# A change to a kernel

A Trainium2 kernel in Tile. Each change is traced through the code before it is run; then its result is given, and at the end why.

## The inputs

From the reference program:

~~~python
D_MODEL = 1024
BATCH = 1
SEQ = 512
DEPTH = 2
DN_HEADS = 8
DN_HEAD_DIM = 128
DN_WIDTH = DN_HEADS * DN_HEAD_DIM
DN_CONV = 4
DN_CHUNK = 64
DA_HEADS = 12
DA_HEAD_DIM = 64
DA_WIDTH = DA_HEADS * DA_HEAD_DIM
DA_PATTERNS = ((128, 1), (512, 4), (2048, 16))
DA_BLOCK = 128
ALIBI_MAX_EXP = 8.0
D_FF = 2816
MACARON_WEIGHT = 0.5
NORM_EPS = 1e-6
N_ADA = 9
IN_SPLITS = (3 * DN_WIDTH, DN_WIDTH, DN_HEADS, DN_HEADS,
             DA_WIDTH, DA_WIDTH, DA_WIDTH, D_MODEL, D_MODEL)
IN_COLS = 3 * DN_WIDTH + DN_WIDTH + 2 * DN_HEADS + 3 * DA_WIDTH + 2 * D_MODEL
kernel_name = "hybrid_deltanet_dilated_attn_macaron_adaln"
_drawn_inputs = setup_inputs
def setup_inputs(seed: int = 0) -> dict:
    key = jax.random.key(seed)
    ks = jax.random.split(key, 24)
    f32 = jnp.float32
    D = D_MODEL
    def nrm(k, shape, scale):
        return jax.random.normal(k, shape, f32) * scale
    x = nrm(ks[0], (BATCH, SEQ, D), 1.0)
    c = nrm(ks[1], (BATCH, D), 1.0)
    ada_w = nrm(ks[2], (DEPTH, D, N_ADA * D), 0.5 * D ** -0.5)
    ada_b = nrm(ks[3], (DEPTH, N_ADA * D), 0.02)
    ln_ffn1 = 1.0 + nrm(ks[4], (DEPTH, D), 0.02)
    ln_mix = 1.0 + nrm(ks[5], (DEPTH, D), 0.02)
    ln_ffn2 = 1.0 + nrm(ks[6], (DEPTH, D), 0.02)
    ffn1_wg = nrm(ks[7], (DEPTH, D, D_FF), D ** -0.5)
    ffn1_wu = nrm(ks[8], (DEPTH, D, D_FF), D ** -0.5)
    ffn1_wd = nrm(ks[9], (DEPTH, D_FF, D), D_FF ** -0.5)
    w_in = nrm(ks[10], (DEPTH, D, IN_COLS), D ** -0.5)
    conv_w = nrm(ks[11], (DEPTH, DN_CONV, 3 * DN_WIDTH), DN_CONV ** -0.5)
    a_log = jnp.log(jax.random.uniform(ks[12], (DEPTH, DN_HEADS), f32, 1.0, 16.0))
    dt = jnp.exp(jax.random.uniform(ks[13], (DEPTH, DN_HEADS), f32,
                                    math.log(1e-3), math.log(1e-1)))
    dt_bias = dt + jnp.log(-jnp.expm1(-dt))
    dn_norm = 1.0 + nrm(ks[14], (DEPTH, DN_HEAD_DIM), 0.02)
    w_a = nrm(ks[15], (DEPTH, DN_WIDTH, D), DN_WIDTH ** -0.5)
    w_b = nrm(ks[16], (DEPTH, DA_WIDTH, D), DA_WIDTH ** -0.5)
    w_o = nrm(ks[17], (DEPTH, D, D), D ** -0.5)
    ffn2_wg = nrm(ks[18], (DEPTH, D, D_FF), D ** -0.5)
    ffn2_wu = nrm(ks[19], (DEPTH, D, D_FF), D ** -0.5)
    ffn2_wd = nrm(ks[20], (DEPTH, D_FF, D), D_FF ** -0.5)
    final_norm = 1.0 + nrm(ks[21], (D,), 0.02)
    return {"x": x, "c": c, "ada_w": ada_w, "ada_b": ada_b,
            "ln_ffn1": ln_ffn1, "ln_mix": ln_mix, "ln_ffn2": ln_ffn2,
            "ffn1_wg": ffn1_wg, "ffn1_wu": ffn1_wu, "ffn1_wd": ffn1_wd,
            "w_in": w_in, "conv_w": conv_w, "a_log": a_log, "dt_bias": dt_bias,
            "dn_norm": dn_norm, "w_a": w_a, "w_b": w_b, "w_o": w_o,
            "ffn2_wg": ffn2_wg, "ffn2_wu": ffn2_wu, "ffn2_wd": ffn2_wd,
            "final_norm": final_norm}
def setup_inputs(seed=0):
    import zlib
    import numpy as np
    out = dict(_drawn_inputs(seed))
    spreads = {}
    factors = {'ln_ffn1': 8.0, 'ln_mix': 8.0, 'ln_ffn2': 8.0, 'dn_norm': 8.0, 'final_norm': 2.75}
    for name, (base, spread) in spreads.items():
        noise = np.random.default_rng([zlib.crc32(name.encode()), seed]).standard_normal(out[name].shape)
        drawn = base * np.exp(spread * noise) if base else spread * noise
        out[name] = __import__('jax').numpy.asarray(drawn.astype(out[name].dtype))
    for name, factor in factors.items():
        out[name] = (out[name] * factor).astype(out[name].dtype)
    return out
~~~

## The kernel

This version passes the check below. Parts that the changes do not touch are left out, as marked.

~~~python
import math
from contextlib import ExitStack
import concourse.bass as bass
import concourse.tile as tile
from concourse import mybir
from concourse._compat import with_exitstack
F32 = mybir.dt.float32
F32R = mybir.dt.float32r
BF = mybir.dt.bfloat16
I32 = mybir.dt.int32
AF = mybir.ActivationFunctionType
OP = mybir.AluOpType
# ... lines 13 to 15 left out
L = 2
D = 1024
S = 512
NF = 8
FF = 22
# ... lines 21 to 27 stand in the diff
T_GA = 51
T_GB = 59
MIX = ([("head", i) for i in range(4)] + [("pair", 0), ("pair", 1), ("head", 4), ("pair", 2), ("head", 5),
                                          ("pair", 3), ("head", 6), ("pair", 4), ("head", 7), ("pair", 5)])
def ffn_order():
    seq = []
    gu = list(range(FF))
    nxt = 0
    for ci, (lo, hi) in enumerate(CHUNKS):
        ahead = min(hi + 1, FF)
# ... lines 38 to 43 left out
def trunk(ctx: ExitStack, tc: tile.TileContext, x, c, ada_w, ada_b, ln, w_gu, w_dn, w_in, conv_w,
# ... lines 45 to 47 left out
    const = ctx.enter_context(tc.tile_pool(name="const", bufs=1))
    wp = ctx.enter_context(tc.tile_pool(name="wp", bufs=1))
    bigp = ctx.enter_context(tc.tile_pool(name="bigp", bufs=NBIG))
    dnp = ctx.enter_context(tc.tile_pool(name="dnp", bufs=1))
# ... lines 52 to 58 left out
    def big(s, shape=(128, 512), dt=F32):
        return bigp.tile(list(shape), dt, name=nm(s), tag="big")
    def bank(s, shape=(128, 512)):
        return psp.tile(list(shape), F32, name=nm(s), tag="ps")
    def small(s, shape, dt=F32, bufs=2):
        return sp.tile(list(shape), dt, name=nm(s), tag=s, bufs=bufs)
    V, A, P, T = nc.vector, nc.scalar, nc.gpsimd, nc.tensor
    cm = const.tile([128, 4, 128], F32, name="cm")
    triu, after, ident, onesm = (cm[:, i, :] for i in range(4))
    caT = [big("ca") for i in range(2)]
    h = [big("h") for k in range(NF)]
    lnt = const.tile([128, 3 * L, NF], F32, name="lnt")
    fin = const.tile([128, NF], F32, name="fin")
    adab = const.tile([128, L, 72], F32, name="adab")
    mod = const.tile([128, L, 72], F32, name="mod")
    acc2 = const.tile([128, L, 72, 2], F32, name="acc2")
    cw = const.tile([128, L, 24, 4], F32, name="cw")
    dnn = const.tile([128, L], F32, name="dnn")
    alog = const.tile([128, L, DH], F32, name="alog")
    dtb = const.tile([128, L, DH], F32, name="dtb")
# ... lines 79 to 96 stand in the diff
            if q[0][1] > 1:
                q[0][1] -= 1
                return
# ... lines 100 to 103 left out
            except StopIteration:
                q.pop(0)
    def run(lane, gen):
        lanes[lane].append([gen, 1])
    def tick():
# ... lines 109 to 116 stand in the diff
    for l in range(L):
        for f in range(2):
            if f == 1:
                units.append((("in", l, T_BA), w_in[l, T_BA], 8))
# ... lines 121 to 135 left out
            for kind, i in ffn_order():
                if kind == "gu":
                    for gu in range(2):
                        units.append((("gu", l, f, i, gu), w_gu[l, f, i, gu], 8))
                else:
                    lo, hi = CHUNKS[i]
# ... lines 142 to 148 stand in the diff
        n = st["load"]
        if n >= len(units):
            return
        key, src, nk = units[n]
        r = wp.tile([128, nk, 128], F32, name=nm("wr"), tag="wr", bufs=NRAW)
# ... lines 154 to 156 left out
    def w_split():
# ... lines 158 to 160 left out
        nk = units[n][2]
        r = raws.pop(n)
        parts = []
        for k0 in range(0, nk, 4):
            m = min(4, nk - k0)
            wh, wl = big("wh", (128, m, 128), F32R), big("wl", (128, m, 128), F32R)
            A.activation(out=wh, in_=r[:, k0:k0 + m], func=AF.Copy)
            V.tensor_tensor(out=wl, in0=r[:, k0:k0 + m], in1=wh.bitcast(F32), op=OP.subtract)
            parts.append((wh, wl))
        splits[n] = [(parts[k // 4][0][:, k % 4, :], parts[k // 4][1][:, k % 4, :]) for k in range(nk)]
        st["split"] += 1
        w_load()
    def w_get(key, ahead=AHEAD):
        n = st["use"]
        assert units[n][0] == key, (units[n][0], key)
        while st["split"] <= min(n + ahead, len(units) - 1):
            w_split()
        st["use"] += 1
        return splits.pop(n)
    Q = 4
    def mm_list(lst):
        for i, (ps, lhsT, rhs, start, stop) in enumerate(lst):
            T.matmul(ps, lhsT=lhsT, rhs=rhs, start=start, stop=stop)
            if i % Q == Q - 1:
                tick()
    def passes(w, xs, ks, sl=slice(0, S)):
        return ([(w[k][0], xs[k][0][:, sl]) for k in ks] + [(w[k][1], xs[k][0][:, sl]) for k in ks]
                + [(w[k][0], xs[k][1][:, sl]) for k in ks])
    def dense(key, xs):
        w = w_get(key)
        ps = bank("mm")
        lst = passes(w, xs, range(len(xs)))
        mm_list([(ps, a, b, i == 0, i == len(lst) - 1) for i, (a, b) in enumerate(lst)])
        return ps
    def dense_late(keys, xs):
        ws = [w_get(k_, ahead=len(keys) - 1 - i) for i, k_ in enumerate(keys)]
        pss = [bank("mm") for _ in keys]
        n = len(xs) - 1
        for w, ps in zip(ws, pss):
            lst = passes(w, xs, range(n))
            mm_list([(ps, a, b, i == 0, False) for i, (a, b) in enumerate(lst)])
        for w, ps in zip(ws, pss):
            lst = passes(w, xs, [n])
            mm_list([(ps, a, b, False, i == 2) for i, (a, b) in enumerate(lst)])
        return pss
    ada_seq = []
    for l in range(L):
# ... lines 208 to 211 left out
        for g in (3, 6):
            for k in range(8):
                cols += [8 * (g + 1) + k, 8 * g + k]
            cols += list(range(8 * (g + 2), 8 * (g + 3)))
        ada_seq += [(l, c_, i) for c_ in cols for i in range(2)]
# ... lines 217 to 234 stand in the diff
        V.scalar_tensor_tensor(out=j, in0=r, scalar=1.0, in1=caT[i], op0=OP.mult, op1=OP.mult,
                               accum_out=acc2[:, l, col, i:i + 1])
        ada["pos"] += 1
    def ada_tick():
        if ada["rate"] <= 0 or ada["pos"] >= ada["stop"]:
            return
        ada["cnt"] += ada["rate"]
# ... lines 242 to 317 stand in the diff
    def split(y, s):
        hi, lo = big(s + "h", dt=F32R), big(s + "l", dt=F32R)
# ... lines 320 to 331 stand in the diff
                pg = pss.pop(0) if pss else dense(("gu", l, f, i, 0), us)
                t = big("t")
                A.activation(out=t, in_=pg, func=AF.Tanh, scale=0.5)
                g2 = big("g2")
                V.scalar_tensor_tensor(out=g2, in0=t, scalar=1.0, in1=pg, op0=OP.add, op1=OP.mult)
                pu = pss.pop(0) if pss else dense(("gu", l, f, i, 1), us)
                y = big("ay")
                V.tensor_tensor(out=y, in0=g2, in1=pu, op=OP.mult)
                act[i] = split(y, "a")
            else:
                if gt is None:
                    g_ = ada_need(l, 6 * f + 2)
                    gt = small("gt", [128, NF])
                    V.tensor_scalar(out=gt, in0=g_, scalar1=0.25, scalar2=None, op0=OP.mult)
                lo, hi = CHUNKS[i]
# ... lines 347 to 353 stand in the diff
                        pd = [dense(("dn", l, f, i, o), xs)]
                    for p in pd:
                        V.scalar_tensor_tensor(out=h[o], in0=p, scalar=gt[:, o:o + 1], in1=h[o],
                                               op0=OP.mult, op1=OP.add)
                        if last:
# ... lines 359 to 365 stand in the diff
            ba = big("ba")
            A.activation(out=ba, in_=pba, func=AF.Copy)
            yield
            pt = bank("bat", [128, NT, 16])
# ... lines 370 to 408 left out
            neg = small("neg", [128, NT, DH])
            V.tensor_scalar(out=neg, in0=ex[:, 0], scalar1=-1.0, scalar2=None, op0=OP.mult)
            sc.update(beta=beta, g=g, eg=ex[:, 0], ed=ex[:, 1], el=ex[:, 2], neg=neg)
        def qkv(kind, hh, ps):
            base = {"q": 0, "k": 8, "v": 16}[kind]
# ... lines 414 to 447 stand in the diff
            P.tensor_scalar(out=ss, in0=ss, scalar1=4 * EPS, scalar2=None, op0=OP.add)
            r = rsqrt_small(P, ss, 2 * NT, "hr")
            cc = small("cc", [128, NT])
            P.tensor_tensor(out=cc, in0=r[:, :NT], in1=r[:, :NT], op=OP.mult)
            P.tensor_tensor(out=cc, in0=cc, in1=sc["beta"][:, :, hh], op=OP.mult)
            ced = small("ced", [128, NT])
            P.tensor_tensor(out=ced, in0=cc, in1=sc["ed"][:, :, hh], op=OP.mult)
            ri = small("ri", [128, NT])
            P.tensor_tensor(out=ri, in0=ss[:, :NT], in1=r[:, :NT], op=OP.mult)
            P.tensor_scalar(out=ri, in0=ri, scalar1=0.5, scalar2=None, op0=OP.mult)
# ... lines 458 to 485 stand in the diff
                                    in_=MT[32 * b:32 * b + 32, 4 * i:4 * i + 4, 32 * b:32 * b + 32])
            pq2 = bank("pq2", [128, NT, 128])
# ... lines 488 to 494 stand in the diff
        def inverse(MT, X, W, ds_m):
            bt = dnp.tile([64, 32, 32], F32, name=nm("bt"), tag="bt")
            R = dnp.tile([64, 32, 32], F32, name=nm("R"), tag="R")
            nc.gpsimd.dma_start(out=bt.rearrange("p j i -> p (j i)"),
                                in_=ds_m.rearrange("b g j i -> (b g) (j i)"))
            P.memset(R, 0.0)
# ... lines 501 to 509 stand in the diff
                tv = tmp[:, :n * m].rearrange("p (a b) -> p a b", b=m)
# ... lines 511 to 518 stand in the diff
                ds_ = drp.tile([4, 16, 32, 32], F32, name=nm("ds"), tag="ds2")
                nc.gpsimd.dma_start(out=ds_.rearrange("b g j i -> (b g) (j i)"),
                                    in_=src.rearrange("p j i -> p (j i)"))
                for b in range(4):
# ... lines 523 to 540 stand in the diff
                    T.matmul(p1[s + 32:s + 64, g, :], lhsT=W[s + 32:s + 64, g, s + 32:s + 64],
                             rhs=Y[s + 32:s + 64, g, :], start=True, stop=True)
            yield
            for g in range(16):
                for s in (0, 64):
                    T.matmul(p2[s:s + 32, g, :], lhsT=Y[s + 32:s + 64, g, :],
                             rhs=W[s + 32:s + 64, g, s + 32:s + 64], start=True, stop=True)
            yield
            for s in (0, 64):
# ... lines 550 to 556 stand in the diff
                for g in range(8):
                    T.matmul(py[64:128, g, :], lhsT=MT[0:64, 8 * q + g, 64:128], rhs=X[0:64, 8 * q + g, :],
                             start=True, stop=True)
                yield
                Y = big("Y2", (128, 8, 64))
# ... lines 562 to 568 stand in the diff
                    T.matmul(pw[0:64, g, :], lhsT=Ys[q][64:128, g, :], rhs=W[64:128, 8 * q + g, 64:128],
                             start=True, stop=True)
                yield
                (A.activation(out=W[0:64, 8 * q:8 * q + 8, 64:128], in_=pw[0:64], func=AF.Copy, scale=-1.0)
# ... lines 573 to 579 stand in the diff
            for t in range(NT):
                tt = slice(128 * t, 128 * t + 128)
                if t:
# ... lines 583 to 589 stand in the diff
                                               in1=hd["vt", hh][:, t, :], op0=OP.mult, op1=OP.add)
# ... lines 591 to 597 stand in the diff
                             rhs=R[:, i, :] if t else hd["vt", hh][:, t, :], start=True, stop=True)
                if t:
                    o = big("o", (128, 4, 128))
# ... lines 601 to 610 stand in the diff
                        T.matmul(pst[:, i, :], lhsT=hd["kt", hh][:, t, :], rhs=w[:, i, :], start=True, stop=True)
                    yield
                    new = big("st", (128, 4, 128))
                    if t == 0:
                        A.activation(out=new, in_=pst, func=AF.Copy)
                    else:
                        for i, hh in enumerate(heads):
                            V.scalar_tensor_tensor(out=new[:, i, :], in0=st_[:, i, :],
                                                   scalar=sc["el"][:, t, hh:hh + 1], in1=pst[:, i, :],
                                                   op0=OP.mult, op1=OP.add)
                    st_ = new
# ... lines 622 to 628 stand in the diff
                    o = big("o", (128, 4, 128))
                    A.activation(out=o, in_=po2, func=AF.Copy)
                hd["o", heads[0], t] = o
                sq = big("osq", (128, 4, 128))
                A.activation(out=sq, in_=o, func=AF.Square)
                if t == 0:
                    hd["ss", heads[0]] = small("oss", [128, 4, NT])
                V.tensor_reduce(out=hd["ss", heads[0]][:, :, t], in_=sq, axis=AX.X, op=OP.add)
            yield
            h0 = heads[0]
            rq = small("rqs", [128, 4, NT])
            for i, hh in enumerate(heads):
                P.tensor_copy(out=rq[:, i, :], in_=hd["rq", hh])
            ss = hd["ss", h0]
            P.tensor_tensor(out=ss, in0=ss, in1=rq, op=OP.mult)
# ... lines 644 to 657 left out
        def post(heads):
            if heads[0] == 0:
                for t in range(NT):
# ... lines 661 to 668 stand in the diff
                    T.transpose(pt[:, t, :], hd["o", heads[0], t][:, i, :], ident)
                yield
                y = big("oy")
                V.scalar_tensor_tensor(out=y, in0=pt.rearrange("p a b -> p (a b)"), scalar=dnh[:, :],
                                       in1=hd["z", hh], op0=OP.mult, op1=OP.mult)
                hd["oa", hh] = split(y, "oa")
                yield
        def attn():
            items = [(p, qt, a) for p in range(6) for qt in range(NT) for a in range(2)]
            N = len(items)
            pr, it = {}, {}
            for i in range(N + 4):
                if 3 <= i < N + 3:
                    x = it[i - 3]
                    x["PT"] = big("PT", (128, NT, 128))
                    n_ = items[i - 3][1] + 1
# ... lines 685 to 689 left out
                    V.tensor_tensor_reduce(out=sn[:, :n], in0=ps[:, :n], in1=pr[p]["al"][a][:, 512 - n:],
                                           op0=OP.add, op1=OP.min, scale=-0.125, scalar=3.0e38, accum_out=mx)
# ... lines 692 to 715 left out
                if i < N:
                    p, qt, a = items[i]
                    if (qt, a) == (0, 0):
# ... lines 719 to 728 stand in the diff
                        r["v"] = big("avt", (128, NT, 128))
                        A.activation(out=r["v"], in_=pv, func=AF.Copy)
# ... lines 731 to 733 left out
                    ps = bank("as")
                    T.matmul(ps[:, :n], lhsT=hd["aq", p][64 * a:64 * a + 64, qt * 128:n],
# ... lines 736 to 745 stand in the diff
        grp = {}
        for kind, i in MIX:
            if kind == "head":
                if i % 4 == 0:
                    grp = dict(MT=dnp.tile([128, 16, 128], F32, name=nm("MT"), tag="MT"),
                               X=dnp.tile([128, 16, 64], F32, name=nm("X"), tag="X"),
                               W=dnp.tile([128, 16, 128], F32, name=nm("W"), tag="W"),
# ... lines 753 to 764 stand in the diff
                    A.activation(out=s, in_=ps, func=AF.Copy)
                    hd[kd, i] = s
# ... lines 767 to 774 left out
        drain("at")
# ... lines 776 to 779 left out
        for o in range(8):
            ps = dense(("in", l, 24 + o), us)
            t = big("zt")
            A.activation(out=t, in_=ps, func=AF.Tanh, scale=0.5)
# ... lines 784 to 797 stand in the diff
            ps = dense(("a", l, o), oas)
            V.scalar_tensor_tensor(out=ga[o], in0=ga[o], scalar=1.0, in1=ps, op0=OP.add, op1=OP.mult)
            V.tensor_tensor(out=ga[o], in0=ga[o], in1=sg[o], op=OP.add)
            ms.append(split(ga[o], "m"))
        g_ = ada_need(l, 5)
        gt = small("gt", [128, NF])
        V.tensor_scalar(out=gt, in0=g_, scalar1=0.5, scalar2=None, op0=OP.mult)
        for k in range(NF):
# ... lines 806 to 834 stand in the diff
    import concourse.bacc as _bacc
    from concourse.bass_utils import run_bass_kernel_spmd as _run
# ... lines 837 to 840 left out
    def cols(w):
        l_, k_, m_ = w.shape
# ... lines 843 to 855 left out
    gu = np.empty((L, 2, FF, 2, 128, D), f32)
# ... lines 857 to 868 left out
    for n_ in ("w_a", "w_b", "w_o"):
# ... lines 870 to 874 left out
    mult = ((dist <= 128).astype(int) + (dist % 4 == 0) + (dist % 16 == 0)) * (dist >= 0)
# ... lines 876 to 884 left out
    for name, a in arrays.items():
        a = np.ascontiguousarray(a)
        feed[f"in_{name}_dram"] = a
        args.append(nc.dram_tensor(f"in_{name}_dram", a.shape, mybir.dt.from_np(a.dtype), kind="ExternalInput").ap())
    args.append(nc.dram_tensor("out_0_dram", (NF, 128, S), F32, kind="ExternalOutput").ap())
# ... lines 890 to 897 left out
~~~

## The check

Each version is built for the chip and then run in the instruction-level simulator with its race detector on. The run must end, and the outputs must be finite and agree with the reference within bounds. A version can fail by a data race, a semaphore race, a deadlock, NaN or inf, wrong values, a read of memory that it has not written, or a refusal by the build. The simulator fills memory that was never written with NaN and refuses most reads of bytes that still belong to an earlier tile. Tile gives a tile its slot at its first write; tiles of one tag take their slots in the order in which the code first writes them, while other ready work may be reordered; a deadlock over slots is found when the kernel is built. The race detector takes semaphore waits and drains, with what follows from them, as order. Queue order serves between TensorE's matmuls and transposes, except in the row-tile case below; on another engine it does not order a compute instruction's write after an earlier compute instruction's read, whatever the distance. It also counts as data races, when nothing orders them, two engines on one PSUM bank and 32-partition quadrant, reads included; two matmuls from different row tiles of one tiling mode into one bank and quadrant; and two Pool instructions in which different Q7 cores both read or both write the same 16 partitions, the cores being counted from each operand's start partition. A wait on an engine's compute instruction covers its earlier compute instructions. Most reads of SBUF or PSUM bytes last written under another tensor's name are refused, padding included.

## Change 1, to the kernel above

~~~diff
--- before.py
+++ after.py
@@ -21,7 +21,7 @@
 NT = 4
 DH = 8
 EPS = 1e-6
-NBIG = 77
+NBIG = 75
 CHUNKS = ((0, 8), (8, 16), (16, 22))
 T_BA = 32
 T_DA = 33
@@ -79,18 +79,14 @@
     for i in range(2):
         nc.sync.dma_start(out=caT[i], in_=bass.AP(tensor=c.tensor, offset=c.offset + 512 * i,
                                                   ap=[[0, 128], [1, 512]]))
-    nc.gpsimd.dma_start(out=adab, in_=ada_b)
-    nc.gpsimd.dma_start(out=lnt, in_=ln)
-    nc.gpsimd.dma_start(out=cm, in_=cmask)
     for k in range(NF):
         nc.sync.dma_start(out=h[k], in_=x[k])
-    nc.gpsimd.dma_start(out=fin, in_=final_norm)
-    nc.gpsimd.dma_start(out=cw, in_=conv_w)
-    nc.gpsimd.dma_start(out=dnn, in_=dn_norm)
+    for t_, s_ in ((cm, cmask), (adab, ada_b), (lnt, ln), (fin, final_norm), (cw, conv_w), (dnn, dn_norm)):
+        nc.gpsimd.dma_start(out=t_, in_=s_)
     for t_, s_ in ((alog, a_log), (dtb, dt_bias)):
         nc.gpsimd.dma_start(out=t_, in_=bass.AP(tensor=s_.tensor, offset=s_.offset,
                                                 ap=[[0, 128], [DH, L], [1, DH]]))
-    lanes = {"dn": [], "at": []}
+    lanes = {"post": [], "dn0": [], "dn1": [], "at": []}
     def step(lane):
         q = lanes[lane]
         while q:
@@ -109,8 +105,8 @@
         for n in lanes:
             step(n)
         ada_tick()
-    def drain(lane):
-        while lanes[lane]:
+    def drain(*names):
+        while any(lanes[n] for n in names):
             for n in lanes:
                 step(n)
     units = []
@@ -142,7 +138,7 @@
                     for o in range(8):
                         units.append((("dn", l, f, i, o),
                                       w_dn[l, f, o][:, lo * 128:hi * 128], hi - lo))
-    NRAW, AHEAD = 3, 3
+    NRAW, AHEAD = 4, 3
     st = {"load": 0, "split": 0, "use": 0}
     raws, splits = {}, {}
     def w_load():
@@ -217,18 +213,18 @@
     ada = {"pos": 0, "load": 0, "cnt": 0, "rate": 0.0, "stop": len(ada_seq)}
     ada_raw = {}
     NADA = 4
-    def ada_load():
+    def ada_load(q):
         n = ada["load"]
         if n < len(ada_seq):
             l, col, i = ada_seq[n]
             r = big("ad")
-            nc.gpsimd.dma_start(out=r, in_=ada_w[l, col][:, 512 * i:512 * i + 512])
+            q.dma_start(out=r, in_=ada_w[l, col][:, 512 * i:512 * i + 512])
             ada_raw[n] = r
             ada["load"] += 1
     def ada_step():
         n = ada["pos"]
         while ada["load"] < min(n + (NADA if ada["rate"] > 0 else 1), ada["stop"]):
-            ada_load()
+            ada_load(nc.gpsimd)
         l, col, i = ada_seq[n]
         r = ada_raw.pop(n)
         j = small("junk", [128, 512], BF, bufs=1)
@@ -242,76 +238,195 @@
         while ada["cnt"] >= 1 and ada["pos"] < ada["stop"]:
             ada["cnt"] -= 1
             ada_step()
-    def ada_need(l, g):
-        last = max(i for i, (l_, c_, _) in enumerate(ada_seq) if l_ == l and c_ // 8 == g)
+    def ada_need(l, g, k=None):
+        sl = slice(8 * g, 8 * g + 8) if k is None else slice(8 * g + k, 8 * g + k + 1)
+        last = max(i for i, (l_, c_, _) in enumerate(ada_seq) if l_ == l and sl.start <= c_ < sl.stop)
         while ada["pos"] <= last:
             ada_step()
-        sl = slice(8 * g, 8 * g + 8)
         m = mod[:, l, sl]
         V.tensor_tensor(out=m, in0=acc2[:, l, sl, 0], in1=acc2[:, l, sl, 1], op=OP.add)
         V.scalar_tensor_tensor(out=m, in0=m, scalar=0.5, in1=adab[:, l, sl], op0=OP.mult, op1=OP.add)
         return m
-    def rsqrt_small(E, v, n, s, iters=3):
+    def rsqrt_ops(E, v, n, s, iters=3):
         y = small(s + "y", [128, n])
         yi = small(s + "i", [128, n], I32)
         vh = small(s + "h", [128, n])
         a = small(s + "a", [128, n])
         E.tensor_scalar(out=yi, in0=v.bitcast(I32), scalar1=-0.5, scalar2=float(0x5F3759DF),
                         op0=OP.mult, op1=OP.add)
+        yield y
         E.tensor_scalar(out=vh, in0=v, scalar1=-0.5, scalar2=None, op0=OP.mult)
+        yield y
         cur = yi.bitcast(F32)
         for _ in range(iters):
             E.tensor_tensor(out=a, in0=cur, in1=cur, op=OP.mult)
+            yield y
             E.tensor_tensor(out=a, in0=a, in1=vh, op=OP.mult)
+            yield y
             if E is P:
                 E.tensor_scalar(out=a, in0=a, scalar1=1.5, scalar2=None, op0=OP.add)
+                yield y
                 E.tensor_tensor(out=y, in0=a, in1=cur, op=OP.mult)
             else:
                 E.scalar_tensor_tensor(out=y, in0=a, scalar=1.5, in1=cur, op0=OP.add, op1=OP.mult)
+            yield y
             cur = y
+    def rsqrt_small(E, v, n, s):
+        for y in rsqrt_ops(E, v, n, s):
+            pass
         return y
     nacc = {}
-    def norm_acc(k):
-        sq = big("sq")
-        A.activation(out=sq, in_=h[k], func=AF.Square)
+    HALF = [slice(0, 256), slice(256, 512)]
+    def norm_acc(k, sl=slice(0, S)):
         if k == 0:
-            nacc["t"] = sq
-        else:
-            V.tensor_tensor(out=nacc["t"], in0=nacc["t"], in1=sq, op=OP.add)
-    def norm_bcast():
-        ps = bank("ns")
-        for t in range(NT):
-            T.matmul(ps[:, t:t + 1], lhsT=nacc["t"][:, 128 * t:128 * t + 128], rhs=onesm[:, 0:1],
-                     start=True, stop=True)
-        v = small("nv", [128, NT])
-        V.tensor_scalar(out=v, in0=ps[:, :NT], scalar1=1.0 / D, scalar2=EPS, op0=OP.mult, op1=OP.add)
-        r = rsqrt_small(V, v, NT, "nr")
-        pb = bank("nb")
-        for t in range(NT):
-            T.matmul(pb[:, 128 * t:128 * t + 128], lhsT=r[:, t:t + 1].to_broadcast([128, 128]), rhs=ident,
-                     start=True, stop=True)
-        return pb
-    def norm_first(l, i, keys):
+            nacc["t"] = big("acc")
+        sq = nacc["t"] if k == 0 else big("sq")
+        A.activation(out=sq[:, sl], in_=h[k][:, sl], func=AF.Square)
+        if k:
+            V.tensor_tensor(out=nacc["t"][:, sl], in0=nacc["t"][:, sl], in1=sq[:, sl], op=OP.add)
+    class Norm:
+        def __init__(self, t0, n):
+            self.t0, self.n, self.acc = t0, n, nacc["t"]
+        def sums(self):
+            self.ps = bank("ns")
+            self.b = self.ps[:, :128 * self.n] if self.n < NT else bank("nb")
+            c0 = 128 * self.n if self.n < NT else 0
+            for i in range(self.n):
+                t = self.t0 + i
+                T.matmul(self.ps[:, c0 + i:c0 + i + 1], lhsT=self.acc[:, 128 * t:128 * t + 128],
+                         rhs=onesm[:, 0:1], start=True, stop=True)
+            self.src = self.ps[:, c0:c0 + self.n]
+        def newton(self):
+            v = small("nv", [128, self.n])
+            V.tensor_scalar(out=v, in0=self.src, scalar1=1.0 / D, scalar2=EPS, op0=OP.mult, op1=OP.add)
+            yield
+            it = rsqrt_ops(V, v, self.n, "nr")
+            for y in it:
+                self.r = y
+                yield
+        def spread(self):
+            for i in range(self.n):
+                T.matmul(self.b[:, 128 * i:128 * i + 128], lhsT=self.r[:, i:i + 1].to_broadcast([128, 128]),
+                         rhs=ident, start=True, stop=True)
+    def gains(l, i):
         sh, sc = ada_need(l, 3 * i), ada_need(l, 3 * i + 1)
-        G = small("G", [128, NF])
+        G = small("G", [128, NF], bufs=4)
         V.scalar_tensor_tensor(out=G, in0=sc, scalar=1.0, in1=lnt[:, 3 * l + i, :], op0=OP.add, op1=OP.mult)
-        ws = [w_get(k_, ahead=len(keys) - 1 - j) for j, k_ in enumerate(keys)]
-        pb = norm_bcast()
+        return G, sh
+    def u_ops(k, u, sl, b, G, sh):
+        n = sl.stop - sl.start
+        y1, y = big("y1"), big("y")
+        V.tensor_tensor(out=y1[:, :n], in0=h[k][:, sl], in1=b, op=OP.mult)
+        A.activation(out=u[0][:, sl], in_=y1[:, :n], func=AF.Identity, scale=G, bias=sh)
+        P.tensor_scalar(out=y[:, :n], in0=y1[:, :n], scalar1=G, scalar2=sh, op0=OP.mult, op1=OP.add)
+        V.tensor_tensor(out=u[1][:, sl], in0=y[:, :n], in1=u[0][:, sl].bitcast(F32), op=OP.subtract)
+    def pull(gen, n=1):
+        for _ in range(n):
+            next(gen, None)
+    def tail(keys, xs, gt, nxt):
+        o0 = NF - len(keys)
+        ws = [w_get(k_, ahead=len(keys) - 1 - i) for i, k_ in enumerate(keys)]
+        pss = [bank("tl") for _ in keys]
+        nk = len(xs)
+        def mms(j, hf):
+            lst = passes(ws[j], xs, range(nk), HALF[hf])
+            return [(pss[j][:, HALF[hf]], a, b, i == 0, i == len(lst) - 1) for i, (a, b) in enumerate(lst)]
+        def upd(j, hf):
+            o, sl = o0 + j, HALF[hf]
+            V.scalar_tensor_tensor(out=h[o][:, sl], in0=pss[j][:, sl], scalar=gt[:, o:o + 1], in1=h[o][:, sl],
+                                   op0=OP.mult, op1=OP.add)
+            norm_acc(o, sl)
+        nws = []
+        G, sh = gains(*nxt[:2]) if nxt else (None, None)
+        for j in range(len(keys)):
+            mm_list(mms(j, 0))
+            upd(j, 0)
+            if nxt and j < 2:
+                nws += [w_get(nxt[2][len(nws) + q], ahead=0) for q in range(2)]
+        n0, n1 = Norm(0, 2), Norm(2, 2)
+        mm_list(mms(0, 1))
+        n0.sums()
+        upd(0, 1)
+        g0 = n0.newton()
+        pull(g0, 20)
+        mm_list(mms(1, 1))
+        upd(1, 1)
+        last = mms(2, 1)
+        mm_list(last[:len(last) // 2])
+        n0.spread()
+        mm_list(last[len(last) // 2:])
+        if nxt is None:
+            upd(2, 1)
+            n1.sums()
+            g1 = n1.newton()
+            pull(g1, 20)
+            n1.spread()
+            for hf, n_ in ((0, n0), (1, n1)):
+                for k in range(NF):
+                    y = big("fy")
+                    V.tensor_tensor(out=y[:, :256], in0=h[k][:, HALF[hf]], in1=n_.b, op=OP.mult)
+                    A.activation(out=y[:, :256], in_=y[:, :256], func=AF.Copy, scale=fin[:, k:k + 1])
+                    nc.sync.dma_start(out=out[k][:, HALF[hf]], in_=y[:, :256])
+            return None
+        pn = [bank("mm") for _ in nws]
+        us = [(big("uh", dt=F32R), big("ul", dt=F32R)) for _ in range(NF)]
+        def first(k, hf):
+            for w, p in zip(nws, pn):
+                for part in range(2):
+                    T.matmul(p[:, HALF[hf]], lhsT=w[k][part], rhs=us[k][0][:, HALF[hf]],
+                             start=k == 0 and part == 0, stop=False)
+        def late(hf):
+            return [(p[:, HALF[hf]], w[k][0], us[k][1][:, HALF[hf]], False, k == NF - 1)
+                    for w, p in zip(nws, pn) for k in range(NF)]
+        def uo(k, hf):
+            u_ops(k, us[k], HALF[hf], (n0, n1)[hf].b, G[:, k:k + 1], sh[:, k:k + 1])
+        g1 = None
+        for k in range(NF):
+            uo(k, 0)
+            first(k, 0)
+            if k == 1:
+                upd(2, 1)
+            if k == 2:
+                n1.sums()
+                g1 = n1.newton()
+            if k >= 2:
+                pull(g1, 3)
+        pull(g1, 20)
+        n1.spread()
+        lt = late(0)
+        for k in range(NF):
+            uo(k, 1)
+            mm_list(lt[4 * k:4 * k + 4])
+        for k in range(NF):
+            first(k, 1)
+        mm_list(late(1))
+        return us, pn
+    def start(l, keys):
+        join = {0: 2, 1: 2, 2: 1, 3: 1}
+        for k in range(NF):
+            norm_acc(k)
+        ws, us = [], []
         pss = [bank("mm") for _ in keys]
-        us = []
         for k in range(NF):
-            y1 = big("y1")
-            V.tensor_tensor(out=y1, in0=h[k], in1=pb, op=OP.mult)
-            hi, lo = big("uh", dt=F32R), big("ul", dt=F32R)
-            A.activation(out=hi, in_=y1, func=AF.Identity, scale=G[:, k:k + 1], bias=sh[:, k:k + 1])
-            y = big("y")
-            V.tensor_scalar(out=y, in0=y1, scalar1=G[:, k:k + 1], scalar2=sh[:, k:k + 1],
-                            op0=OP.mult, op1=OP.add)
-            V.tensor_tensor(out=lo, in0=y, in1=hi.bitcast(F32), op=OP.subtract)
-            us.append((hi, lo))
-            for w, ps in zip(ws, pss):
-                T.matmul(ps, lhsT=w[k][0], rhs=hi, start=k == 0, stop=False)
-                T.matmul(ps, lhsT=w[k][1], rhs=hi, start=False, stop=False)
+            for _ in range(4):
+                ada_load(nc.sync)
+            for _ in range(join.get(k, 0)):
+                ws.append(w_get(keys[len(ws)], ahead=0))
+            if k == 0:
+                nm_ = Norm(0, NT)
+                nm_.sums()
+                pull(nm_.newton(), 20)
+                nm_.spread()
+            sh, sc = ada_need(l, 0, k), ada_need(l, 1, k)
+            G = small("G", [128, 1], bufs=4)
+            V.scalar_tensor_tensor(out=G, in0=sc, scalar=1.0, in1=lnt[:, 3 * l, k:k + 1], op0=OP.add, op1=OP.mult)
+            us.append((big("uh", dt=F32R), big("ul", dt=F32R)))
+            u_ops(k, us[k], slice(0, S), nm_.b, G, sh)
+            old = len(ws) - join.get(k, 0)
+            for j, w in enumerate(ws):
+                for q in range(k if j < old else 0, k + 1):
+                    for part in range(2):
+                        T.matmul(pss[j], lhsT=w[q][part], rhs=us[q][0], start=q == 0 and part == 0, stop=False)
         for w, ps in zip(ws, pss):
             mm_list([(ps, w[k][0], us[k][1], False, k == NF - 1) for k in range(NF)])
         return us, pss
@@ -320,12 +435,11 @@
         A.activation(out=hi, in_=y, func=AF.Copy)
         V.tensor_tensor(out=lo, in0=y, in1=hi.bitcast(F32), op=OP.subtract)
         return hi, lo
-    def ffn(l, f):
+    def ffn(l, f, us, pss, nxt):
         act = {}
         ada["rate"] = 0.34
         ada["stop"] = 144 if (l, f) == (0, 0) else len(ada_seq)
         seq = ffn_order()
-        us, pss = norm_first(l, 2 * f, [("gu", l, f, 0, 0), ("gu", l, f, 0, 1), ("gu", l, f, 1, 0)])
         gt = None
         for kind, i in seq:
             if kind == "gu":
@@ -347,7 +461,7 @@
                 xs = [act.pop(j) for j in range(lo, hi)]
                 last = i == len(CHUNKS) - 1
                 o = 0
-                while o < NF:
+                while o < (NF - 3 if last else NF):
                     if last and o == 0:
                         pd = dense_late([("dn", l, f, i, q) for q in range(3)], xs)
                     else:
@@ -359,7 +473,8 @@
                             norm_acc(o)
                         o += 1
         ada["rate"] = 0.0
-    def mixer(l):
+        return tail([("dn", l, f, i, q) for q in range(NF - 3, NF)], xs, gt, nxt)
+    def mixer(l, us, pss, nxt):
         hd = {}
         sc = {}
         def g_chain(pba):
@@ -414,34 +529,44 @@
             w = cw[:, l, base + hh, :]
             y = big("cy")
             A.activation(out=y, in_=ps, func=AF.Copy, scale=w[:, 3:4])
+            yield
             for j in range(1, 4):
                 V.scalar_tensor_tensor(out=y[:, j:], in0=ps[:, :S - j], scalar=w[:, 3 - j:4 - j],
                                        in1=y[:, j:], op0=OP.mult, op1=OP.add)
+            yield 2
             t = big("ct")
             A.activation(out=t, in_=y, func=AF.Tanh, scale=0.5)
+            yield
             s = big("cs" + kind)
             V.scalar_tensor_tensor(out=s, in0=t, scalar=1.0, in1=y, op0=OP.add, op1=OP.mult)
+            if kind == "q":
+                yield
+                sq = big("sqq")
+                A.activation(out=sq, in_=s, func=AF.Square)
+                hd["sqq", hh] = sq
             hd[kind, hh] = s
         def head_prep(hh, MT, i, ds_m):
-            kT, qT, vT = hd["k", hh], hd["q", hh], hd["v", hh]
+            while ("v", hh) not in hd or "neg" not in sc:
+                yield
+            kT, qT, vT, sqq = hd["k", hh], hd["q", hh], hd["v", hh], hd.pop(("sqq", hh))
             pk = bank("pk", [128, NT, 128])
             for t in range(NT):
                 T.transpose(pk[:, t, :], kT[:, 128 * t:128 * t + 128], ident)
-            sqq = big("sqq")
-            A.activation(out=sqq, in_=qT, func=AF.Square)
             gu = big("gu", (128, NT, 128))
             P.tensor_tensor(out=gu, in0=triu[:, None, :].to_broadcast([128, NT, 128]),
                             in1=sc["g"][:, :, hh:hh + 1].to_broadcast([128, NT, 128]), op=OP.mult)
             yield
             sqk = big("sqk", (128, NT, 128))
             A.activation(out=sqk, in_=pk, func=AF.Square)
+            kt = big("kt", (128, NT, 128))
+            A.activation(out=kt, in_=pk, func=AF.Copy)
             ss = small("ss", [128, 2 * NT])
             V.tensor_reduce(out=ss[:, :NT], in_=sqk, axis=AX.X, op=OP.add)
             pq = bank("pq")
             for t in range(NT):
                 T.matmul(pq[:, t:t + 1], lhsT=sqq[:, 128 * t:128 * t + 128], rhs=onesm[:, 0:1],
                          start=True, stop=True)
-            yield
+            yield 2
             V.tensor_copy(out=ss[:, NT:], in_=pq[:, :NT])
             pd = bank("pd", [128, NT, 128])
             T.matmul(pd, lhsT=after, rhs=gu, start=True, stop=True)
@@ -458,28 +583,26 @@
             rq = small("rq", [128, NT], bufs=9)
             P.tensor_scalar(out=rq, in0=r[:, NT:], scalar1=128 ** -0.5, scalar2=None, op0=OP.mult)
             hd["rq", hh] = rq
-            yield
+            yield 2
             E = big("E", (128, NT, 128))
             A.activation(out=E, in_=pd, func=AF.Exp)
-            yield
-            P.tensor_tensor(out=E, in0=E, in1=triu[:, None, :].to_broadcast([128, NT, 128]), op=OP.mult)
-            P.tensor_tensor(out=E, in0=E, in1=cc.unsqueeze(2).to_broadcast([128, NT, 128]), op=OP.mult)
-            yield
-            kt = big("kt", (128, NT, 128))
-            V.tensor_tensor(out=kt, in0=pk, in1=ced.unsqueeze(2).to_broadcast([128, NT, 128]), op=OP.mult)
-            hd["kt", hh] = kt
             pv = bank("pv", [128, NT, 128])
             for t in range(NT):
                 T.transpose(pv[:, t, :], vT[:, 128 * t:128 * t + 128], ident)
             yield
+            P.tensor_tensor(out=E, in0=E, in1=triu[:, None, :].to_broadcast([128, NT, 128]), op=OP.mult)
+            P.tensor_tensor(out=E, in0=E, in1=cc.unsqueeze(2).to_broadcast([128, NT, 128]), op=OP.mult)
             vt = big("vt", (128, NT, 128))
             V.tensor_tensor(out=vt, in0=pv, in1=ri.unsqueeze(2).to_broadcast([128, NT, 128]), op=OP.mult)
             hd["vt", hh] = vt
+            P.tensor_tensor(out=kt, in0=kt, in1=ced.unsqueeze(2).to_broadcast([128, NT, 128]), op=OP.mult)
+            hd["kt", hh] = kt
+            yield
             pm = bank("pm", [128, NT, 128])
             for t in range(NT):
                 tt = slice(128 * t, 128 * t + 128)
                 T.matmul(pm[:, t, :], lhsT=kT[:, tt], rhs=kT[:, tt], start=True, stop=True)
-            yield
+            yield 2
             V.tensor_tensor(out=MT[:, 4 * i:4 * i + 4, :], in0=pm, in1=E, op=OP.mult)
             for b in range(4):
                 nc.gpsimd.dma_start(out=ds_m[b, 4 * i:4 * i + 4].rearrange("g j i -> j g i"),
@@ -488,7 +611,7 @@
             for t in range(NT):
                 tt = slice(128 * t, 128 * t + 128)
                 T.matmul(pq2[:, t, :], lhsT=kT[:, tt], rhs=qT[:, tt], start=True, stop=True)
-            yield
+            yield 2
             qk = big("qk", (128, NT, 128))
             V.tensor_tensor(out=qk, in0=pq2, in1=E, op=OP.mult)
             hd["qk", hh] = qk
@@ -501,9 +624,7 @@
             P.memset(R.rearrange("p j i -> p (j i)")[:, 0:1024:33], 1.0)
             P.memset(W, 0.0)
             P.memset(X, 0.0)
-            yield
-            yield
-            yield
+            yield 6
             for j in range(31):
                 n, m = 31 - j, j + 1
                 tmp = dnp.tile([64, 256], F32, name=nm("tmp"), tag="tmp")
@@ -511,8 +632,7 @@
                 V.tensor_tensor(out=tv, in0=bt[:, j, j + 1:].unsqueeze(2).to_broadcast([64, n, m]),
                                 in1=R[:, j:j + 1, :m].to_broadcast([64, n, m]), op=OP.mult)
                 V.tensor_tensor(out=R[:, j + 1:, :m], in0=R[:, j + 1:, :m], in1=tv, op=OP.subtract)
-                if j % 2:
-                    yield
+                yield
             RT = dnp.tile([64, 32, 32], F32, name=nm("RT"), tag="bt")
             V.tensor_copy(out=RT, in_=R.rearrange("p j i -> p i j"))
             for src, dst, wide in ((R, X, False), (RT, W, True)):
@@ -523,18 +643,17 @@
                     c0 = 32 * b if wide else 32 * (b % 2)
                     nc.gpsimd.dma_start(out=dst[32 * b:32 * b + 32, :, c0:c0 + 32],
                                         in_=ds_[b].rearrange("g j i -> j g i"))
-            for _ in range(5):
-                yield
+            yield 14
             py = bank("py", [128, 16, 32])
             for g in range(16):
                 for s in (0, 64):
                     T.matmul(py[s + 32:s + 64, g, :], lhsT=MT[s:s + 32, g, s + 32:s + 64],
                              rhs=X[s:s + 32, g, 0:32], start=True, stop=True)
-            yield
+            yield 2
             Y = big("Y", (128, 16, 32))
             A.activation(out=Y[32:64], in_=py[32:64], func=AF.Copy)
             V.tensor_copy(out=Y[96:128], in_=py[96:128])
-            yield
+            yield 2
             p1, p2 = bank("pt21", [128, 16, 32]), bank("pw12", [128, 16, 32])
             for g in range(16):
                 for s in (0, 64):
@@ -550,7 +669,7 @@
                 A.activation(out=X[s + 32:s + 64, :, 0:32], in_=p1[s + 32:s + 64], func=AF.Copy, scale=-1.0)
                 V.tensor_scalar(out=W[s:s + 32, :, s + 32:s + 64], in0=p2[s:s + 32], scalar1=-1.0,
                                 scalar2=None, op0=OP.mult)
-            yield
+            yield 3
             Ys = []
             for q in range(2):
                 py = bank("py2", [128, 8, 64])
@@ -562,7 +681,7 @@
                 (A.activation(out=Y[64:128], in_=py[64:128], func=AF.Copy) if q == 0 else
                  V.tensor_copy(out=Y[64:128], in_=py[64:128]))
                 Ys.append(Y)
-            yield
+            yield 2
             for q in range(2):
                 pw = bank("pw2", [128, 8, 64])
                 for g in range(8):
@@ -573,7 +692,7 @@
                  if q == 0 else
                  V.tensor_scalar(out=W[0:64, 8 * q:8 * q + 8, 64:128], in0=pw[0:64], scalar1=-1.0,
                                  scalar2=None, op0=OP.mult))
-            yield
+            yield 2
         def scan(heads, W):
             st_ = None
             n = len(heads)
@@ -583,7 +702,7 @@
                     p1 = bank("p1", [128, 4, 128])
                     for i, hh in enumerate(heads):
                         T.matmul(p1[:, i, :], lhsT=hd["k", hh][:, tt], rhs=st_[:, i, :], start=True, stop=True)
-                    yield
+                    yield 2
                     R = big("R", (128, 4, 128))
                     for i, hh in enumerate(heads):
                         V.scalar_tensor_tensor(out=R[:, i, :], in0=p1[:, i, :], scalar=sc["neg"][:, t, hh:hh + 1],
@@ -591,7 +710,7 @@
                     po = bank("po", [128, 4, 128])
                     for i, hh in enumerate(heads):
                         T.matmul(po[:, i, :], lhsT=hd["q", hh][:, tt], rhs=st_[:, i, :], start=True, stop=True)
-                    yield
+                    yield 2
                 pw = bank("pw", [128, 4, 128])
                 for i, hh in enumerate(heads):
                     T.matmul(pw[:, i, :], lhsT=W[:, 4 * i + t, :],
@@ -601,10 +720,10 @@
                     for i, hh in enumerate(heads):
                         A.activation(out=o[:, i, :], in_=po[:, i, :], func=AF.Copy,
                                      scale=sc["eg"][:, t, hh:hh + 1])
-                yield
+                yield 2
                 w = big("w", (128, 4, 128))
                 A.activation(out=w, in_=pw, func=AF.Copy)
-                yield
+                yield 2
                 if t < NT - 1:
                     pst = bank("pst", [128, 4, 128])
                     for i, hh in enumerate(heads):
@@ -622,7 +741,7 @@
                 po2 = bank("po2", [128, 4, 128])
                 for i, hh in enumerate(heads):
                     T.matmul(po2[:, i, :], lhsT=hd["qk", hh][:, t, :], rhs=w[:, i, :], start=True, stop=True)
-                yield
+                yield 2
                 if t:
                     V.tensor_tensor(out=o, in0=o, in1=po2, op=OP.add)
                 else:
@@ -661,8 +780,7 @@
                     o = big("o", (128, 4, 128))
                     nc.gpsimd.dma_start(out=o, in_=hd["o", 0, t])
                     hd["o", 0, t] = o
-                for _ in range(4):
-                    yield
+                yield 8
             for i, hh in enumerate(heads):
                 pt = bank("pt", [128, NT, 128])
                 for t in range(NT):
@@ -719,10 +837,7 @@
                         while ("av", p) not in hd:
                             yield
                         r = pr[p] = {"al": []}
-                        for a_ in range(2):
-                            b_ = big("al")
-                            nc.gpsimd.dma_start(out=b_, in_=alibi[2 * p + a_])
-                            r["al"].append(b_)
+                        r["al"] = hd["al", p]
                         pv = bank("pav", [128, NT, 128])
                         for t in range(NT):
                             T.transpose(pv[:, t, :], hd["av", p][:, 128 * t:128 * t + 128], ident)
@@ -736,10 +851,9 @@
                              rhs=hd["ak", p][64 * a:64 * a + 64, :n], start=True, stop=True)
                     it[i] = {"s": ps}
                 yield
-        us, pss = norm_first(l, 1, [("in", l, T_BA), ("in", l, 8), ("in", l, 0)])
         dnh = small("dnh", [128, 1])
         V.tensor_scalar(out=dnh, in0=dnn[:, l:l + 1], scalar1=0.5, scalar2=None, op0=OP.mult)
-        run("dn", g_chain(pss.pop(0)))
+        run("dn0", g_chain(pss.pop(0)))
         hs = drp.tile([NF, 128, S], F32, name=nm("hs"), tag="hs")
         for k in range(NF):
             nc.gpsimd.dma_start(out=hs[k], in_=h[k])
@@ -753,12 +867,18 @@
                                ds=drp.tile([4, 16, 32, 32], F32, name=nm("dsm"), tag="dsm"))
                 for kd, base in (("k", 8), ("q", 0), ("v", 16)):
                     ps = pss.pop(0) if pss else dense(("in", l, base + i), us)
-                    qkv(kd, i, ps)
-                run("dn", head_prep(i, grp["MT"], i % 4, grp["ds"]))
+                    run("post", qkv(kd, i, ps))
+                lane = f"dn{i // 4}"
+                run(lane, head_prep(i, grp["MT"], i % 4, grp["ds"]))
                 if i % 4 == 3:
-                    run("dn", inverse(grp["MT"], grp["X"], grp["W"], grp["ds"]))
-                    run("dn", scan(list(range(i - 3, i + 1)), grp["W"]))
+                    run(lane, inverse(grp["MT"], grp["X"], grp["W"], grp["ds"]))
+                    run(lane, scan(list(range(i - 3, i + 1)), grp["W"]))
             else:
+                hd["al", i] = []
+                for a_ in range(2):
+                    b_ = big("al")
+                    nc.sync.dma_start(out=b_, in_=alibi[2 * i + a_])
+                    hd["al", i].append(b_)
                 for b, kd in enumerate(("aq", "ak", "av")):
                     ps = dense(("in", l, T_DA + 6 * b + i), us)
                     s = big(kd)
@@ -784,14 +904,14 @@
             V.scalar_tensor_tensor(out=t, in0=t, scalar=1.0, in1=ps, op0=OP.add, op1=OP.mult)
             hd["z", o] = t
             if o % 4 == 3:
-                run("dn", post(list(range(o - 3, o + 1))))
+                run("dn1", post(list(range(o - 3, o + 1))))
         ga = []
         for o in range(8):
             ps = dense(("in", l, T_GA + o), us)
             t = big("ga")
             A.activation(out=t, in_=ps, func=AF.Tanh, scale=0.5)
             ga.append(t)
-        drain("dn")
+        drain("dn0", "dn1")
         oas = [hd["oa", i] for i in range(8)]
         ms = []
         for o in range(8):
@@ -806,29 +926,24 @@
             h[k] = big("h")
             nc.gpsimd.dma_start(out=h[k], in_=hs[k])
         o = 0
-        while o < NF:
+        while o < NF - 3:
             pd = (dense_late([("o", l, q) for q in range(3)], ms) if o == 0 else [dense(("o", l, o), ms)])
             for p in pd:
                 V.scalar_tensor_tensor(out=h[o], in0=p, scalar=gt[:, o:o + 1], in1=h[o],
                                        op0=OP.mult, op1=OP.add)
                 norm_acc(o)
                 o += 1
+        return tail([("o", l, q) for q in range(NF - 3, NF)], ms, gt, nxt)
     for i in range(2):
         t = big("ct")
         A.activation(out=t, in_=caT[i], func=AF.Tanh, scale=0.5)
         V.scalar_tensor_tensor(out=caT[i], in0=t, scalar=1.0, in1=caT[i], op0=OP.add, op1=OP.mult)
-    for k in range(NF):
-        norm_acc(k)
+    cur = start(0, [("gu", 0, 0, i, q) for i in range(3) for q in range(2)])
     for l in range(L):
-        ffn(l, 0)
-        mixer(l)
-        ffn(l, 1)
-    pb = norm_bcast()
-    for k in range(NF):
-        y = big("fy")
-        V.tensor_tensor(out=y, in0=h[k], in1=pb, op=OP.mult)
-        A.activation(out=y, in_=y, func=AF.Copy, scale=fin[:, k:k + 1])
-        nc.sync.dma_start(out=out[k], in_=y)
+        cur = ffn(l, 0, *cur, (l, 1, [("in", l, T_BA), ("in", l, 8), ("in", l, 0), ("in", l, 16)]))
+        cur = mixer(l, *cur, (l, 2, [("gu", l, 1, i, q) for i in range(2) for q in range(2)]))
+        cur = ffn(l, 1, *cur, (l + 1, 0, [("gu", l + 1, 0, i, q) for i in range(2) for q in range(2)])
+                  if l + 1 < L else None)
 def kernel(x, c, ada_w, ada_b, ln_ffn1, ln_mix, ln_ffn2, ffn1_wg, ffn1_wu, ffn1_wd, w_in, conv_w,
            a_log, dt_bias, dn_norm, w_a, w_b, w_o, ffn2_wg, ffn2_wu, ffn2_wd, final_norm):
     import numpy as np
~~~

### Trace

1. The hunks, in order.
- `NBIG` 77 to 75: slots of tag "big".
- Constant loads reordered on the Pool queue; lanes become post, dn0, dn1, at.
- `drain(*names)`; `NRAW` 3 to 4 (tag "wr").
- `ada_load(q)`; `ada_need` takes an optional column.
- `rsqrt_ops` as a generator; `norm_acc` by slice; `Norm`, `gains`, `u_ops`, `tail`, `start`.
- `ffn` and `mixer` take `us, pss, nxt` and end in `tail`.
- `qkv` is a lane generator; `head_prep` waits for "v" and "neg" and copies `kt` early; many `yield n`.
- alibi tiles load on the sync queue into `hd["al", i]`.
- The final norm moves into `tail`.

2. Space. `NBIG` releases 2 x 2048 = 4096 bytes per partition. One more "wr" buffer of 8 x 128 x 4 adds 4096. "G" gains two small buffers. The full total cannot be formed from the printed lines; the growth is tens of bytes.

3. Do the weight keys still come in unit order? `w_get` asserts it. The last chunk runs `while o < (NF - 3 if last else NF)`: `dense_late` takes o = 0..2, `dense` takes 3 and 4, `tail` takes 5..7. Then `nws += [w_get(nxt[2][len(nws) + q], ahead=0) ...]`: `len(nws)` is 0 inside the first comprehension and 2 in the second, so keys 0,1 then 2,3. For the mixer these are T_BA, 8, 0, 16, matching `g_chain(pss.pop(0))` and then k, q, v of head 0. `start` joins 2+2+1+1 = 6 keys, `gu` i = 0..2. The order is consistent.

4. Do the half-bank groups in `tail` lose partial sums? The Trainium skill's PSUM page says that a start clears the written bits of the whole bank in the quadrants written, not the data. `mms(j, 0)` runs start to stop before `mms(j, 1)` starts in that bank, so half 0 is complete. In `pn`, half 0 accumulates through `first(k, 0)` for k = 0..7, then `lt[4 * k:4 * k + 4]` covers 4 weights x 8 = 32 entries, all issued before `first(0, 1)` starts half 1. No group is open when another clears. `Norm` puts sums in columns 256 and 257 and the spread in 0..255; every matmul there is a complete start/stop, so clearing bits is harmless.

5. Are there enough banks in `tail`? Three "tl", one "ns", four "mm" make 8, and the second "ns" is first written at k = 2. By then `upd(0, 1)`, `upd(1, 1)` and `upd(2, 1)` (k = 1) stand earlier in the code, so the "tl" banks are released. `start` has ns, nb and six mm: also 8. The pool's size is in an unseen line.

6. Values of the norm. `norm_acc(0)` takes `nacc["t"]` and squares into it; o = 0..4 run whole, o = 5..7 by halves. `n0.sums()` comes after the three `upd(j, 0)`; `n1.sums()` comes after `upd(2, 1)`. `newton` yields 1 + 2 + 9 = 12 times; k = 2..7 pulls 18, then 20 more, so `self.r` is final before `n1.spread()`. Half-written "sq", "y1" and "y" tiles are read only in their written halves. The final branch writes both halves of each `out[k]`.

7. Adaptive modulation. `start` loads 4 per k and consumes columns k and 8+k, two halves each: 4 steps, if lines 208 to 211 interleave them as g = 3 and 6 do. If they did not, `ada_step` would still load what it lacks at `ada["load"] < min(n + ..., ada["stop"])`. The value does not depend on that order.

8. Operand rules. `u_ops` gives Pool only SBUF (`y1`, `G`, `sh`); b in PSUM goes to the Vector engine with one PSUM input. `kt` is now copied from PSUM by the Scalar engine and scaled by Pool in SBUF. All start at partition 0, so each Q7 core keeps its partitions.

9. Names written before they are read. The post lane is FIFO, so "v" follows "q" and its `hd["sqq", hh]`; `head_prep` waits on `("v", hh) not in hd or "neg" not in sc`. `hd["al", i]` is filled before the pair's dense calls. `post` for heads 0..3 sits on dn1 behind the scan of heads 4..7, while dn0 began its own scan far earlier, so `hd["o", 0, t]` exists by then.

10. Single-buffer `dnp` with two lanes: can MT of group 1 block group 0? Each dense gives 24/4 = 6 ticks. Head 3 is queued near tick 54 and head 4 near 108. Group 0's inverse (6 + 31 + 14 + some 10 ticks) starts near 72, so its last MT read falls near 133. Head 4's MT write falls near 123, ahead of that read in code. That write must wait for the old tile's release. The remaining readers need only banks and other tags, not the new MT, and may be scheduled first; one "pm" bank is held meanwhile. X and W of group 1 are first written after head 7 (near 232), beyond group 0's scan. This is a stall, not a cycle.

11. Does "big" overrun 75 slots? This is the sharp question, since longer yields keep tiles live longer. Near tick 163: caT 2, us 16, four split weights 16, heads 0..3 with k, q, kt, vt, qk 20, head 4 with 5, head 5 in progress about 6, scan temporaries about 5: 70. Pair 3 adds two alibi tiles and one or two projections: about 73. The storage of finished attention outputs is in left-out lines. kt of group 0 goes after the third `pst`, near 165, which relieves four. The count is close to 75 and not shown to cross it.

12. Step 10 treated the bank stall alone. With attention's banks (partly unseen), two lanes, post and dense together could approach 8. Readers of held banks can still run, as they write other tags; a cycle would need "big" full as well. No printed line closes this fully.

13. Weighing. Unit order, PSUM groups, norm timing and lane dependencies all close. The riskiest new access is the second-half start in a `pn` bank that holds half 0; it is closed by `lt[4 * k:4 * k + 4]` finishing before `first(k, 1)`. The remaining hazard is a slot deadlock under `NBIG = 75`, possible but not demonstrated. The forecast is a pass, with deadlock as the main alternative.

Verdict before the run: it passes the check (chance of passing: 64 in 100).

### Result

The version deadlocked.

~~~text
DeadlockException: Deadlock detected!
Tile MT_1284_5127 (needed by I-5725, InstTensorTensor from kernel.py::606) is waiting for a slot of tag 'MT' of pool 'dnp' (bufs=1); all of that tag's slots are held by MT_974_3939.
If the tiles on a line above must be live at the same time, raise bufs= for their tag or give some of them another tag.
  line 1008, in kernel: with tile.TileContext(nc) as tc:
~~~

## Trying a fix

I-5725, at line 606, is head_prep's V.tensor_tensor into MT; MT_1284_5127 waits for the single MT buffer, held by MT_974_3939, the previous MT, most likely group 0's of the same layer. Lane dn1 set it off: with the printed yields, head 4 is queued near tick 108 and writes MT near 122, while dn0's inverse, begun near 72, issues its last MT matmuls, into "py2", near 133. So the new tile's first write stands in the code before the old tile's last reads. The message does not show what else those reads wait on. A repair can put that write behind them. A second MT buffer would take 8192 bytes per partition of unproven space. A gate before "pm" takes none and holds no bank. By count, X and W of group 1 come after group 0's scan.

~~~diff
--- before.py
+++ after.py
@@ -599,4 +599,6 @@
             hd["kt", hh] = kt
             yield
+            while hh > 3 and "mt" not in hd:
+                yield
             pm = bank("pm", [128, NT, 128])
             for t in range(NT):
@@ -682,4 +684,5 @@
                  V.tensor_copy(out=Y[64:128], in_=py[64:128]))
                 Ys.append(Y)
+            hd["mt"] = True
             yield 2
             for q in range(2):
~~~

The key "mt" appears only after both "py2" rounds, so head 4 cannot write the new MT before the old one's last reads in code order. Every tick and drain also steps dn0, so the gate opens. Head 4 waits about ten ticks and should finish before head 5 is ready, so few "big" tiles live longer. The main risk is a second deadlock over the 75 "big" slots or the banks, or a fault that this one hid. Chance of passing: 72 in 100.

The patched version passed the check.

The pass confirms that the MT write, placed after both `py2` rounds, no longer deadlocks; the pass itself does not show which wait closed the cycle, and the patched version was not run on a chip. The patch cures the fault for the check. It gives up the overlap of head 4's tail, from `pm` on, with group 0's inverse up to its second `py2` round. By the same counts head 4 reaches the gate near tick 120 and the key appears near 134, so the wait is nearer fourteen ticks than ten. The tick counts rest partly on left-out lines. X and W of group 1 still rely on such counts, so group 1's `inverse` is another place to guard.

## Why change 1 failed

Two rules decide together. Tile's, on slots: tiles of one tag are first written in code order, and with `bufs=1` the new MT needs the release of the old one, which follows its last reader; and, under `tc.manual_schedule()`, each engine issues its instructions in the order written, so one that has to wait holds up everything behind it. Before the change, the single lane "dn" kept head 4's `head_prep` behind group 0's `inverse` and `scan`, so every old reader stood first. The old readers were held up through that fixed order: Vector's copy into `Y[96:128]` stands behind the blocked MT write, and the `py2` matmuls stand on TensorE behind the `p1` matmuls, which need that copy.

On a chip. The build stops while the instructions are being ordered, so no program exists and nothing reaches a chip.

The trace in hindsight. Step 10 found the right overlap and the right order, with the write near 123 and the last read near 133, and then closed it with "The remaining readers need only banks and other tags, not the new MT, and may be scheduled first". Those other tags were assumed free to overtake. But before its last read of MT, `inverse` still has to write `Y`, half of it by a Vector copy, and under `tc.manual_schedule()` that copy keeps its written place, behind the blocked MT write.

Step 12's "Readers of held banks can still run, as they write other tags" does not fit head 4's `pm` bank: its only reader is the MT write, the blocked one. That step admitted that nothing printed closed the matter, yet step 13 counted the lane dependencies as closed and forecast a pass. It named a slot deadlock as the remaining hazard, but tied it to `NBIG = 75`; the patched version passes with 75 unchanged.

For X and W, step 10 looked at timing alone. No printed line enforces that order, though the patched version passed without a guard there.

To carry over. When one FIFO lane is split in two, check each tag both lanes write against its `bufs`. It is safe when the new tile's first write stands after the last reader of the tile whose slot it needs. Where it stands earlier, nothing on that reader's path may wait for the new tile, directly, through slots of other tags that are also granted in code order, or by standing behind the blocked write on an engine whose order `tc.manual_schedule()` fixes.
